# First raw-Bass version of the whole Hymba pool/conformer/PEER block: per-engine programs with hand-placed SBUF aliases, PSUM banks and semaphores

A Trainium2 kernel in raw Bass, reviewed for correctness before it was run.

## The reference

~~~python
import math
import jax, jax.numpy as jnp
from jax import lax
import numpy as np
D_MODEL = 2048
BATCH = 1
SEQ = 256
DEPTH = 1
N_META = 16
MIX_WIDTH = D_MODEL
POOL_WIDTH = MIX_WIDTH // 2
CONV_WIDTH = MIX_WIDTH - POOL_WIDTH
POOL_WINDOWS = (2, 4, 8, 16)
N_POOL_GROUPS = len(POOL_WINDOWS)
POOL_GROUP_DIM = POOL_WIDTH // N_POOL_GROUPS
CONV_HEADS = 8
CONV_KSIZE = 31
IN_WIDTH = POOL_WIDTH + 2 * CONV_WIDTH
PEER_HEADS = 8
PEER_NKEYS = 128
PEER_EXPERTS = PEER_NKEYS * PEER_NKEYS
PEER_QDIM = 256
PEER_HALF = PEER_QDIM // 2
PEER_TOPK = 16
PEER_ROWS = 16
RMS_EPS = 1e-6
LN_EPS = 1e-5
kernel_name = "hymba_pool_conformer_peer_block"
def rms_norm(x, g):
    xf = x.astype(jnp.float32)
    y = xf * lax.rsqrt(jnp.mean(xf * xf, axis=-1, keepdims=True) + RMS_EPS)
    return (y * g.astype(jnp.float32)).astype(x.dtype)
def layer_norm(x, g, b):
    xf = x.astype(jnp.float32)
    mu = jnp.mean(xf, axis=-1, keepdims=True)
    xc = xf - mu
    var = jnp.mean(xc * xc, axis=-1, keepdims=True)
    y = xc * lax.rsqrt(var + LN_EPS) * g.astype(jnp.float32) + b.astype(jnp.float32)
    return y.astype(x.dtype)
def causal_multiscale_pool(xp):
    T = xp.shape[1]
    xf = xp.astype(jnp.float32)
    c0 = jnp.concatenate([jnp.zeros_like(xf[:, :1]), jnp.cumsum(xf, axis=1)], axis=1)
    t = jnp.arange(T, dtype=jnp.int32)
    win = jnp.array(POOL_WINDOWS, dtype=jnp.int32)
    lo = jnp.maximum(t[:, None] + 1 - win[None, :], 0)
    g_idx = jnp.arange(N_POOL_GROUPS, dtype=jnp.int32)[None, :]
    window_sum = c0[:, 1:] - c0[:, lo, g_idx]
    count = (t[:, None] + 1 - lo).astype(jnp.float32)
    mean = window_sum / count[None, :, :, None]
    return (mean - xf).astype(xp.dtype)
def causal_depthwise_conv(x, w, b):
    C = x.shape[-1]
    K = w.shape[0]
    y = lax.conv_general_dilated(
        x, w[:, None, :], window_strides=(1,), padding=[(K - 1, 0)],
        dimension_numbers=("NWC", "WIO", "NWC"), feature_group_count=C)
    return y + b
def peer_ffn(xn, wq, keys, down, up):
    B, T, D = xn.shape
    q = (xn @ wq).reshape(B, T, PEER_HEADS, 2, PEER_HALF)
    s = jnp.einsum("bthpd,hpnd->bthpn", q, keys).astype(jnp.float32)
    sv, si = lax.top_k(s, PEER_TOPK)
    cand_score = (sv[..., 0, :, None] + sv[..., 1, None, :]).reshape(B, T, PEER_HEADS, PEER_TOPK * PEER_TOPK)
    cand_idx = (si[..., 0, :, None] * PEER_NKEYS + si[..., 1, None, :]).reshape(B, T, PEER_HEADS, PEER_TOPK * PEER_TOPK)
    top_score, pos = lax.top_k(cand_score, PEER_TOPK)
    expert_idx = jnp.take_along_axis(cand_idx, pos, axis=-1)
    gate = jax.nn.softmax(top_score, axis=-1).astype(xn.dtype)
    R = B * T
    nb = R // PEER_ROWS
    def block(args):
        xb, ib, gb = args
        u = jnp.take(down, ib, axis=0)
        hidden = jnp.einsum("rd,rhkd->rhk", xb, u)
        act = gb * jax.nn.gelu(hidden, approximate=False)
        v = jnp.take(up, ib, axis=0)
        return jnp.einsum("rhk,rhkd->rd", act, v)
    out = lax.map(block, (xn.reshape(nb, PEER_ROWS, D),
                          expert_idx.reshape(nb, PEER_ROWS, PEER_HEADS, PEER_TOPK),
                          gate.reshape(nb, PEER_ROWS, PEER_HEADS, PEER_TOPK)))
    return out.reshape(B, T, D)
def setup_inputs(seed: int = 0) -> dict:
    key = jax.random.key(seed)
    ks = jax.random.split(key, 20)
    f32 = jnp.float32
    D, L = D_MODEL, DEPTH
    def nrm(k, shape, scale):
        return jax.random.normal(k, shape, f32) * scale
    return {
        "x": nrm(ks[0], (BATCH, SEQ, D), 1.0),
        "meta_tokens": nrm(ks[1], (N_META, D), 1.0),
        "mix_norm_g": 1.0 + nrm(ks[2], (L, D), 0.02),
        "w_in": nrm(ks[3], (L, D, IN_WIDTH), D ** -0.5),
        "pool_w": nrm(ks[4], (L, N_POOL_GROUPS, POOL_GROUP_DIM, POOL_GROUP_DIM), POOL_GROUP_DIM ** -0.5),
        "pool_scale": 1.0 + nrm(ks[5], (L, POOL_WIDTH), 0.02),
        "conv_dw_w": nrm(ks[6], (L, CONV_KSIZE, CONV_WIDTH), CONV_KSIZE ** -0.5),
        "conv_dw_b": nrm(ks[7], (L, CONV_WIDTH), 0.02),
        "conv_ln_g": 1.0 + nrm(ks[8], (L, CONV_WIDTH), 0.02),
        "conv_ln_b": nrm(ks[9], (L, CONV_WIDTH), 0.02),
        "conv_pw_w": nrm(ks[10], (L, CONV_WIDTH, CONV_WIDTH), CONV_WIDTH ** -0.5),
        "conv_pw_b": nrm(ks[11], (L, CONV_WIDTH), 0.02),
        "w_out": nrm(ks[12], (L, MIX_WIDTH, D), MIX_WIDTH ** -0.5),
        "ffn_norm_g": 1.0 + nrm(ks[13], (L, D), 0.02),
        "peer_wq": nrm(ks[14], (L, D, PEER_HEADS * PEER_QDIM), D ** -0.5),
        "peer_keys": nrm(ks[15], (L, PEER_HEADS, 2, PEER_NKEYS, PEER_HALF), PEER_HALF ** -0.5),
        "peer_down": nrm(ks[16], (L, PEER_EXPERTS, D), D ** -0.5),
        "peer_up": nrm(ks[17], (L, PEER_EXPERTS, D), 0.5),
        "final_norm_g": 1.0 + nrm(ks[18], (D,), 0.02),
    }
def reference(x, meta_tokens, mix_norm_g, w_in, pool_w, pool_scale, conv_dw_w, conv_dw_b,
              conv_ln_g, conv_ln_b, conv_pw_w, conv_pw_b, w_out, ffn_norm_g, peer_wq,
              peer_keys, peer_down, peer_up, final_norm_g):
    B = x.shape[0]
    meta = jnp.broadcast_to(meta_tokens[None].astype(x.dtype), (B, N_META, D_MODEL))
    h = jnp.concatenate([meta, x], axis=1)
    T = h.shape[1]
    for l in range(DEPTH):
        hn = rms_norm(h, mix_norm_g[l])
        proj = hn @ w_in[l]
        xp = proj[..., :POOL_WIDTH]
        xa = proj[..., POOL_WIDTH:POOL_WIDTH + CONV_WIDTH]
        xg = proj[..., POOL_WIDTH + CONV_WIDTH:]
        pooled = causal_multiscale_pool(xp.reshape(B, T, N_POOL_GROUPS, POOL_GROUP_DIM))
        ya = jnp.einsum("btgc,gcd->btgd", pooled, pool_w[l]).reshape(B, T, POOL_WIDTH) * pool_scale[l]
        glu = xa * jax.nn.sigmoid(xg)
        cv = causal_depthwise_conv(glu, conv_dw_w[l], conv_dw_b[l])
        cv = jax.nn.silu(layer_norm(cv, conv_ln_g[l], conv_ln_b[l]))
        yb = cv @ conv_pw_w[l] + conv_pw_b[l]
        h = h + jnp.concatenate([ya, yb], axis=-1) @ w_out[l]
        h = h + peer_ffn(rms_norm(h, ffn_norm_g[l]), peer_wq[l], peer_keys[l], peer_down[l], peer_up[l])
    h = rms_norm(h, final_norm_g)
    return h[:, N_META:]
_drawn_inputs = setup_inputs
def setup_inputs(seed=0):
    import zlib
    import numpy as np
    out = dict(_drawn_inputs(seed))
    spreads = {}
    factors = {}
    for name, (base, spread) in spreads.items():
        noise = np.random.default_rng([zlib.crc32(name.encode()), seed]).standard_normal(out[name].shape)
        drawn = base * np.exp(spread * noise) if base else spread * noise
        out[name] = __import__('jax').numpy.asarray(drawn.astype(out[name].dtype))
    for name, factor in factors.items():
        out[name] = (out[name] * factor).astype(out[name].dtype)
    return out
~~~

## The kernel

A first version; none has passed the check yet.

The kernel computes the whole block on one core with one hand-synchronised program per engine. It streams weights through four raw slots and runs the front matmuls in fp32. The expert FFN becomes two dense products over all 16384 experts, with each operand split into high and low fp32r parts. Routing uses max8/max_index ranking, and one-hot matmuls build the gate matrix. Gating, gelu and weight splitting are interleaved so that PE, ACT and DVE stay busy, and early buffers share the space of the later `gated` tensor.

~~~python
from contextlib import ExitStack
import concourse.bass as bass
from concourse import mybir
P = 128
F32 = mybir.dt.float32
F32R = mybir.dt.float32r
U32 = mybir.dt.uint32
ALU = mybir.AluOpType
ACT = mybir.ActivationFunctionType
AX = mybir.AxisListType
D = 2048
KD = D // P
META, SEQ = 16, 256
T = META + SEQ
TT = SEQ // P
W = 1024
CT = W // P
TAPS = 31
PAD = TAPS - 1 - META
WINDOWS = (2, 4, 8, 16)
HEADS, TOPK, NKEYS = 8, 16, 128
SLOTS = HEADS * TOPK
RMS_EPS, LN_EPS = 1e-6, 1e-5
LOWEST = -3.4028235e38
CHUNK = 1024
PROJ_TILES = 3 * CT
C_PROJ = 2 * PROJ_TILES
C_PW = CT
C_POOL = 2
C_OUT = 2 * KD
C_WQ = 2 * KD
FRONT = C_PROJ + C_PW + C_POOL + C_OUT + C_WQ
RAW = 4
PIECE = CHUNK // 2
SPLIT = 4
UP0 = FRONT + 2 * NKEYS
HALF = NKEYS // 2
TOK = 4
PLAIN_TILES = 32
ROUTE_TILE = 24
CONV_OPS = TAPS + 1
RANK_OPS = 32
RANK_READ = 16
TAIL_OPS = 19
STEPS = SEQ // TOK
V_MIX, V_PS, V_DW, V_DB, V_LG, V_LB, V_PB, V_FFN = 0, 16, 24, 272, 280, 288, 296, 304
V_COLS = 320
def bass_hymba_peer_block(nc, hT_d, x_d, front_d, down_d, up_d, keys_d, vec_d, fg_d, out_d):
    spill_d = nc.dram_tensor("residual", (P, TT, D), F32, kind="Internal").ap()
    base = nc.sbuf_base + (-nc.sbuf_base) % 64
    top = [base]
    def at(name, shape, dt, offset):
        return nc.alloc_sbuf_tensor_at(name, shape, dt, offset=offset)
    def place(name, shape, dt):
        n = 4
        for s in shape[1:]:
            n *= s
        offset = top[0]
        top[0] += n + (-n) % 32
        return at(name, shape, dt, offset), offset
    gated, o_gated = place("gated", [P, NKEYS, SEQ], F32)
    raw, o_raw = place("raw", [P, RAW, CHUNK], F32)
    wh, _ = place("wh", [P, SPLIT, PIECE], F32R)
    wl, _ = place("wl", [P, SPLIT, PIECE], F32R)
    xh, o_xh = place("xh", [P, KD, SEQ], F32R)
    xl, o_xl = place("xl", [P, KD, SEQ], F32R)
    ident, _ = place("ident", [P, P], F32)
    iota, _ = place("iota", [P, P], F32)
    one_j, o_one = place("one_j", [P, 2, TOK, P], F32)
    one_i, _ = place("one_i", [P, 2, TOK, HALF], F32)
    gelu, _ = place("gelu", [P, 2, SEQ], F32)
    slot_t, _ = place("slot_t", [P, 3, SEQ], F32)
    small, _ = place("small", [P, 16], F32)
    assert top[0] <= nc.sbuf_usable_end, (top[0], nc.sbuf_usable_end)
    ah = at("ah", [P, 2, SEQ], F32R, o_one)
    al = at("al", [P, 2, SEQ], F32R, o_one + 2048)
    def early(name, shape, offset, dt=F32):
        return at(name, shape, dt, o_gated + offset)
    hn = early("hn", [P, KD, T], 0)
    glu = early("glu", [P, CT, PAD + T], 17408)
    cv = early("cv", [P, CT, SEQ], 26624)
    xp = early("xp", [P, CT, T], 34816)
    sum_a = early("sum_a", [P, CT, T], 43520)
    sum_b = early("sum_b", [P, CT, T], 52224)
    sig = early("sig", [P, 2, T], 60928)
    odd = early("odd", [P, SEQ], 63232)
    pooled = early("pooled", [P, CT, SEQ], 65536)
    y = early("y", [P, KD, SEQ], 73728)
    cv_sq = early("cv_sq", [P, CT, SEQ], 73728)
    act_cv = early("act_cv", [P, CT, SEQ], 90112)
    res = early("res", [P, TT, D], 98304)
    sq = early("sq", [P, 2, T], 114688)
    rstd1 = early("rstd1", [P, T], 116864)
    rstd2 = early("rstd2", [P, SEQ], 118016)
    vec = early("vec", [P, V_COLS], 119040)
    ones = early("ones", [P, P], 120320)
    junk = early("junk", [P, D], 120832)
    xn = early("xn", [P, TT, D], 0)
    xT = early("xT", [P, KD, SEQ], 17408)
    keys = early("keys", [P, 2 * HEADS, NKEYS], 65536)
    qT = early("qT", [P, 2, SEQ], 73728)
    sv = early("sv", [P, TT, HEADS, 2, TOPK], 75776)
    si_u = early("si_u", [P, TT, HEADS, 2, TOPK], 77824, U32)
    si = early("si", [P, TT, HEADS, 2, TOPK], 79872)
    left = early("left", [P, TT, NKEYS], 81920)
    cand = early("cand", [P, TT, TOPK * TOPK], 82944)
    cand_left = early("cand_left", [P, TT, TOPK * TOPK], 84992)
    topv = early("topv", [P, TT, HEADS, TOPK], 87040)
    pos = early("pos", [P, TT, HEADS, TOPK], 88064, U32)
    pos_u = early("pos_u", [P, 2, TT * SLOTS], 89088, U32)
    pos_f = early("pos_f", [P, 2, TT * SLOTS], 91136)
    route = early("route", [P, 3, TT, SLOTS], 93184)
    norm = early("norm", [P, 2, TT * HEADS], 96256)
    match = early("match", [P, SLOTS, TOPK], 120832)
    res2 = at("res2", [P, TT, D], F32, o_xl)
    fg = at("fg", [P, D], F32, o_xh)
    junk2 = at("junk2", [P, D], F32, o_xh + 8192)
    outb = at("outb", [P, TT, D], F32, o_raw)
    ctx = ExitStack()
    ps = ctx.enter_context(nc.psum_tensor("ps", [P, 8, 512], F32))
    def sem(name):
        return ctx.enter_context(nc.semaphore(name))
    s_hT = [sem(f"hT_loaded{g}") for g in range(4)]
    s_raw = [sem(f"raw_loaded{s}") for s in range(RAW)]
    s_vec, s_x, s_keys, s_fg, s_res2 = sem("vec_loaded"), sem("x_loaded"), sem("keys_loaded"), sem("fg_loaded"), sem("res2_loaded")
    s_spill, s_out = sem("residual_spilled"), sem("out_stored")
    ones_ready, iota_ready, pad_ready, ident_ready = sem("ones_ready"), sem("iota_ready"), sem("pad_ready"), sem("ident_ready")
    front_used, wh_ready, wl_ready, piece_used = sem("front_used"), sem("wh_ready"), sem("wl_ready"), sem("piece_used")
    sq_ready, sq_used, var1, std1, rs1, hn_ready = sem("sq_ready"), sem("sq_used"), sem("var1"), sem("std1"), sem("rs1"), sem("hn_ready")
    sig_ready, glu_ready, tap_done = sem("sig_ready"), sem("glu_ready"), sem("tap_done")
    mean_done, xc_ready, cvsq_ready, var_done = sem("mean_done"), sem("xc_ready"), sem("cvsq_ready"), sem("var_done")
    var2, std2, rs2, ln_ready, silu_ready = sem("var2"), sem("std2"), sem("rs2"), sem("ln_ready"), sem("silu_ready")
    xp_ready, pool_step, pooled_ready = sem("xp_ready"), sem("pool_step"), sem("pooled_ready")
    y_ready, res_ready = sem("y_ready"), sem("res_ready")
    ssq3, var3, std3, rs3, xn_ready = sem("ssq3"), sem("var3"), sem("std3"), sem("rs3"), sem("xn_ready")
    xT_ps, xT_ready, xh_ready, xl_ready = sem("xT_ps"), sem("xT_ready"), sem("xh_ready"), sem("xl_ready")
    q_ready, score_done, rank = sem("q_ready"), sem("score_done"), sem("rank")
    z_ready, e_ready, tail, route_ps, slot_ready = sem("z_ready"), sem("e_ready"), sem("tail"), sem("route_ps"), sem("slot_ready")
    gelu_ready, tile_ready = sem("gelu_ready"), sem("tile_ready")
    eq_ready, onehot_ready, g_done, g_read = sem("eq_ready"), sem("onehot_ready"), sem("g_done"), sem("g_read")
    ah_ready, al_ready = sem("ah_ready"), sem("al_ready")
    h3_ready, ssq4, var4, std4, rs4, fin = sem("h3_ready"), sem("ssq4"), sem("var4"), sem("std4"), sem("rs4"), sem("fin")
    block = ctx.enter_context(nc.Block())
    def chunk(table, index):
        return table[bass.ds(index, 1)].rearrange("a p f -> (a p) f")
    def loads(c):
        return 16 * (c // RAW + 1)
    def gated_tile(i):
        return gated[:, bass.ds(i, 1), :].rearrange("p a t -> p (a t)")
    def bcast(ap, count):
        return ap.rearrange("p (n o) -> p n o", o=1).broadcast_to((P, ap.shape[1], count))
    @block.sync
    def _(sp):
        for g in range(4):
            sp.dma_start(hn[:, 4 * g:4 * g + 4, :], hT_d[:, 4 * g:4 * g + 4, :]).then_inc(s_hT[g], 16)
            if g == 0:
                sp.dma_start(vec[:], vec_d).then_inc(s_vec, 16)
        for c in range(RAW):
            sp.dma_start(raw[:, c, :], chunk(front_d, c)).then_inc(s_raw[c], 16)
        sp.dma_start(res[:], x_d).then_inc(s_x, 16)
        groups = (C_PROJ + C_PW + C_POOL) // RAW
        with sp.Fori(1, groups) as it:
            for u in range(RAW):
                sp.wait_ge(front_used, it * RAW + (u + 1 - RAW))
                sp.dma_start(raw[:, u, :], chunk(front_d, it * RAW + u)).then_inc(s_raw[u], 16)
        for c in range(RAW * groups, RAW * groups + RAW):
            sp.wait_ge(front_used, c - RAW + 1)
            sp.dma_start(raw[:, c % RAW, :], chunk(front_d, c)).then_inc(s_raw[c % RAW], 16)
        sp.wait_ge(front_used, C_PROJ + C_PW + C_POOL)
        sp.dma_start(keys[:], keys_d).then_inc(s_keys, 16)
        with sp.Fori(groups + 1, FRONT // RAW) as it:
            for u in range(RAW):
                sp.wait_ge(front_used, it * RAW + (u + 1 - RAW))
                sp.dma_start(raw[:, u, :], chunk(front_d, it * RAW + u)).then_inc(s_raw[u], 16)
        for c in range(FRONT - FRONT % RAW, FRONT + RAW):
            table, first = (front_d, 0) if c < FRONT else (down_d, FRONT)
            sp.wait_ge(front_used, c - RAW + 1)
            sp.dma_start(raw[:, c % RAW, :], chunk(table, c - first)).then_inc(s_raw[c % RAW], 16)
        for table, first, skip in ((down_d, FRONT, 1), (up_d, UP0, 0)):
            with sp.Fori(skip, 2 * NKEYS // RAW) as it:
                for u in range(RAW):
                    slot = (first + u) % RAW
                    sp.wait_ge(wl_ready, it * (2 * RAW) + 2 * (first - FRONT + u - RAW) + 2)
                    sp.dma_start(raw[:, slot, :], chunk(table, it * RAW + u)).then_inc(s_raw[slot], 16)
        for t in range(TT):
            sp.wait_ge(fin, t + 1)
            sp.dma_start(out_d[t], outb[:, t, :]).then_inc(s_out, 16)
        sp.wait_ge(s_out, 16 * TT)
    @block.gpsimd
    def _(pool):
        nc.gpsimd.memset(ones[:], 1.0).then_inc(ones_ready, 1)
        nc.gpsimd.memset(glu[:, :, 0:PAD], 0.0).then_inc(pad_ready, 1)
        nc.gpsimd.iota(iota[:], [[1, P]], base=0, channel_multiplier=0,
                       allow_small_or_imprecise_dtypes=True).then_inc(iota_ready, 1)
        nc.gpsimd.iota(small[:, 0:1], [[0, 1]], base=0, channel_multiplier=1,
                       allow_small_or_imprecise_dtypes=True).then_inc(iota_ready, 1)
        step = 0
        for g, window in enumerate(WINDOWS):
            tiles = slice(2 * g, 2 * g + 2)
            pool.wait_ge(xp_ready, 2 * g + 2)
            src, span = xp, 1
            while span < window:
                dst = sum_b if src is sum_a else sum_a
                lo = 2 * span - 1
                nc.gpsimd.tensor_tensor(dst[:, tiles, lo:T], src[:, tiles, lo:T], src[:, tiles, lo - span:T - span],
                                        ALU.add).then_inc(pool_step, 1)
                step += 1
                pool.wait_ge(pool_step, step)
                src, span = dst, 2 * span
            dst = sum_b if src is sum_a else sum_a
            nc.gpsimd.tensor_scalar(dst[:, tiles, META:T], src[:, tiles, META:T], 1.0 / window, None,
                                    ALU.mult).then_inc(pool_step, 1)
            step += 1
            pool.wait_ge(pool_step, step)
            nc.gpsimd.tensor_tensor(pooled[:, tiles, :], dst[:, tiles, META:T], xp[:, tiles, META:T],
                                    ALU.subtract).then_inc(pooled_ready, 1)
        for k in range(KD):
            pool.wait_ge(xh_ready, k + 1)
            nc.gpsimd.tensor_tensor(xl[:, k, :], xT[:, k, :], xh[:, k, :].bitcast(F32), ALU.subtract).then_inc(xl_ready, 1)
    @block.scalar
    def _(act):
        for k in range(KD):
            if k % 4 == 0:
                act.wait_ge(s_hT[k // 4], 16)
            if k >= 2:
                act.wait_ge(sq_used, k - 1)
            nc.scalar.activation(sq[:, k % 2, :], hn[:, k, :], ACT.Square).then_inc(sq_ready, 1)
        act.wait_ge(var1, 1)
        nc.scalar.activation(rstd1[:], rstd1[:], ACT.Sqrt).then_inc(std1, 1)
        def glu_gate(c, u):
            act.wait_ge(front_used, c * 4 + 4)
            nc.scalar.activation(sig[:, u, :], ps[:, 2 * u + 1, 0:T], ACT.Sigmoid).then_inc(sig_ready, 1)
        for u in range(2):
            glu_gate(u, u)
        with act.Fori(1, CT // 2) as it:
            for u in range(2):
                act.wait_ge(glu_ready, it * 2 + (u - 1))
                glu_gate(it * 2 + u, u)
        def keep_xp(n):
            act.wait_ge(front_used, 2 * (2 * CT + n + 1))
            nc.scalar.activation(xp[:, n, :], ps[:, n % 4, 0:T], ACT.Copy).then_inc(xp_ready, 1)
        for n in range(4):
            keep_xp(n)
        act.wait_ge(xc_ready, 1)
        nc.scalar.activation(cv_sq[:], cv[:], ACT.Square).then_inc(cvsq_ready, 1)
        for n in range(4, 6):
            keep_xp(n)
        act.wait_ge(var2, 1)
        nc.scalar.activation(rstd2[:], rstd2[:], ACT.Sqrt).then_inc(std2, 1)
        act.wait_ge(ln_ready, 1)
        for k in range(CT):
            nc.scalar.activation(act_cv[:, k, :], cv[:, k, :], ACT.Silu, bias=vec[:, V_LB + k:V_LB + k + 1],
                                 scale=vec[:, V_LG + k:V_LG + k + 1]).then_inc(silu_ready, 1)
        for n in range(6, 8):
            keep_xp(n)
        for m in range(CT):
            act.wait_ge(front_used, C_PROJ + m + 1)
            nc.scalar.activation(y[:, CT + m, :], ps[:, m % 4, 0:SEQ], ACT.Identity,
                                 bias=vec[:, V_PB + m:V_PB + m + 1]).then_inc(y_ready, 1)
        for m in range(CT):
            act.wait_ge(front_used, C_PROJ + C_PW + m // 4 + 1)
            nc.scalar.activation(y[:, m, :], ps[:, m % 4, 0:SEQ], ACT.Copy,
                                 scale=vec[:, V_PS + m:V_PS + m + 1]).then_inc(y_ready, 1)
        for t in range(TT):
            act.wait_ge(res_ready, 4 + 2 * t + 2)
            if t:
                act.wait_ge(ssq3, t)
            nc.scalar.activation(junk[:], res[:, t, :], ACT.Square, accum_out=small[:, 2 + t:3 + t]).then_inc(ssq3, 1)
        act.wait_ge(var3, 1)
        nc.scalar.activation(small[:, 2:4], small[:, 2:4], ACT.Sqrt).then_inc(std3, 1)
        act.dma_start(spill_d, res[:]).then_inc(s_spill, 16)
        for k in range(KD):
            act.wait_ge(xT_ps, k + 1)
            nc.scalar.activation(xT[:, k, :], ps[:, k // 2, (k % 2) * SEQ:(k % 2) * SEQ + SEQ], ACT.Copy,
                                 scale=vec[:, V_FFN + k:V_FFN + k + 1]).then_inc(xT_ready, 1)
        act.wait_ge(xT_ready, KD)
        for k in range(KD):
            nc.scalar.activation(xh[:, k, :], xT[:, k, :], ACT.Copy).then_inc(xh_ready, 1)
        def query(n, u):
            act.wait_ge(front_used, n * 2 + (FRONT - C_WQ + 2))
            nc.scalar.activation(qT[:, u, :], ps[:, u, 0:SEQ], ACT.Copy).then_inc(q_ready, 1)
        for u in range(2):
            query(u, u)
        with act.Fori(1, HEADS) as it:
            for u in range(2):
                act.wait_ge(score_done, it * 2 + (u - 1))
                query(it * 2 + u, u)
        def high(first, it, u, reused=True):
            for part in range(4):
                c = first + 2 * u + part // 2
                act.wait_ge(s_raw[c % RAW], it * 16 + loads(c))
                if reused:
                    act.wait_ge(piece_used, it * 8 + (2 * (c - FRONT) + part % 2 - SPLIT + 1))
                nc.scalar.activation(wh[:, part, :], raw[:, c % RAW, (part % 2) * PIECE:(part % 2 + 1) * PIECE],
                                     ACT.Copy).then_inc(wh_ready, 1)
        def gelu_into(out, i, u):
            act.wait_ge(piece_used, i * 4 + 4)
            nc.scalar.activation(out, ps[:, u, 0:SEQ], ACT.Gelu).then_inc(gelu_ready, 1)
        high(FRONT, 0, 0, reused=False)
        act.wait_ge(z_ready, 1)
        nc.scalar.activation(route[:, 2], route[:, 2], ACT.Exp).then_inc(e_ready, 1)
        high(FRONT, 0, 1)
        act.wait_ge(s_spill, 16)
        gelu_into(gated_tile(0), 0, 0)
        def direct_tiles(lo, hi):
            with act.Fori(lo // 2, hi // 2) as it:
                for u in range(2):
                    high(FRONT, it, u)
                    gelu_into(gated_tile(it * 2 + (u - 1)), it * 2 + (u - 1), (u + 1) % 2)
        direct_tiles(2, ROUTE_TILE)
        act.wait_ge(route_ps, 1)
        for r in range(3):
            nc.scalar.activation(slot_t[:, r, :], ps[:, 4 + r, 0:SEQ], ACT.Copy).then_inc(slot_ready, 1)
        direct_tiles(ROUTE_TILE, HALF)
        high(FRONT, HALF // 2, 0)
        gelu_into(gated_tile(HALF - 1), HALF - 1, 1)
        for i in (HALF + 1, HALF + 2, HALF + 3):
            high(FRONT, i // 2, i % 2)
            if i > HALF + 2:
                act.wait_ge(tile_ready, i - HALF - 2)
            gelu_into(gelu[:, (i - 1) % 2, :], i - 1, (i - 1) % 2)
        with act.Fori(HALF // 2 + 2, NKEYS // 2) as it:
            for u in range(2):
                high(FRONT, it, u)
                act.wait_ge(tile_ready, it * 2 + (u - HALF - 2))
                gelu_into(gelu[:, (u + 1) % 2, :], it * 2 + (u - 1), (u + 1) % 2)
        def high_gated(i, u):
            nc.scalar.activation(ah[:, u, :], gated_tile(i), ACT.Copy).then_inc(ah_ready, 1)
        high(UP0, 0, 0)
        act.wait_ge(tile_ready, HALF - 2)
        gelu_into(gelu[:, 1, :], NKEYS - 1, 1)
        act.dma_start(res2[:], spill_d).then_inc(s_res2, 16)
        act.dma_start(fg[:], fg_d).then_inc(s_fg, 16)
        act.wait_ge(g_read, 2 * STEPS)
        for i in range(2):
            high_gated(i, i)
        high(UP0, 0, 1)
        act.wait_ge(tile_ready, NKEYS - HALF)
        high_gated(2, 0)
        with act.Fori(1, NKEYS // 2 - 1) as it:
            for u in range(2):
                high(UP0, it, u)
                high_gated(it * 2 + (u + 1), (u + 1) % 2)
        high(UP0, NKEYS // 2 - 1, 0)
        high_gated(NKEYS - 1, 1)
        high(UP0, NKEYS // 2 - 1, 1)
        for t in range(TT):
            act.wait_ge(h3_ready, 4 * t + 4)
            if t:
                act.wait_ge(ssq4, t)
            nc.scalar.activation(junk2[:], res2[:, t, :], ACT.Square, accum_out=small[:, 6 + t:7 + t]).then_inc(ssq4, 1)
            act.wait_ge(var4, t + 1)
            nc.scalar.activation(small[:, 6 + t:7 + t], small[:, 6 + t:7 + t], ACT.Sqrt).then_inc(std4, 1)
    @block.tensor
    def _(pe):
        matmul = nc.tensor.matmul
        pe.wait_ge(ones_ready, 1)
        for k in range(KD):
            pe.wait_ge(sq_ready, k + 1)
            matmul(ps[:, 4, 0:T], ones[:], sq[:, k % 2, :], start=(k == 0), stop=(k == KD - 1)).then_inc(sq_used, 1)
        def proj_tile(it, u, first=False):
            for half in range(2):
                c = 2 * u + half
                pe.wait_ge(s_raw[c % RAW], it * 32 + loads(c))
                for k in range(8):
                    kk = 8 * half + k
                    if first:
                        pe.wait_ge(hn_ready, kk + 1)
                    m = matmul(ps[:, u, 0:T], raw[:, c % RAW, k * P:(k + 1) * P], hn[:, kk, :],
                               start=(kk == 0), stop=(kk == KD - 1))
                m.then_inc(front_used, 1)
        for u in range(4):
            proj_tile(0, u, first=(u == 0))
        with pe.Fori(1, 2 * CT // 4) as it:
            for u in range(4):
                if u % 2 == 0:
                    pe.wait_ge(glu_ready, it * 2 + (u // 2 - 1))
                proj_tile(it, u)
        for u in range(4):
            if u % 2 == 0:
                pe.wait_ge(glu_ready, CT + u // 2 - 1)
            proj_tile(4, u)
        for k in range(CT):
            pe.wait_ge(tap_done, CONV_OPS * (k + 1))
            m = matmul(ps[:, 5, 0:SEQ], ones[:], cv[:, k, :], start=(k == 0), stop=(k == CT - 1))
        m.then_inc(mean_done, 1)
        for u in range(2):
            pe.wait_ge(xp_ready, u + 1)
            proj_tile(5, u)
        pe.wait_ge(cvsq_ready, 1)
        for k in range(CT):
            m = matmul(ps[:, 6, 0:SEQ], ones[:], cv_sq[:, k, :], start=(k == 0), stop=(k == CT - 1))
        m.then_inc(var_done, 1)
        for u in range(2, 4):
            pe.wait_ge(xp_ready, u + 1)
            proj_tile(5, u)
        for m in range(CT):
            c = C_PROJ + m
            pe.wait_ge(s_raw[c % RAW], loads(c))
            if m < 4:
                pe.wait_ge(xp_ready, 5 + m)
            else:
                pe.wait_ge(y_ready, m - 3)
            for k in range(CT):
                pe.wait_ge(silu_ready, k + 1)
                last = matmul(ps[:, m % 4, 0:SEQ], raw[:, c % RAW, k * P:(k + 1) * P], act_cv[:, k, :],
                              start=(k == 0), stop=(k == CT - 1))
            last.then_inc(front_used, 1)
        for q in range(C_POOL):
            c = C_PROJ + C_PW + q
            pe.wait_ge(s_raw[c % RAW], loads(c))
            for g in (2 * q, 2 * q + 1):
                pe.wait_ge(pooled_ready, g + 1)
                for d in range(2):
                    m = 2 * g + d
                    pe.wait_ge(y_ready, CT + m - 3)
                    for k in range(2):
                        block_at = ((g % 2 * 2 + d) * 2 + k) * P
                        last = matmul(ps[:, m % 4, 0:SEQ], raw[:, c % RAW, block_at:block_at + P],
                                      pooled[:, 2 * g + k, :], start=(k == 0), stop=(k == 1))
            last.then_inc(front_used, 1)
        for half in range(2):
            for n in range(KD):
                k = (n + CT) % KD
                c = C_PROJ + C_PW + C_POOL + half * KD + n
                pe.wait_ge(s_raw[c % RAW], loads(c))
                pe.wait_ge(y_ready, n + 1 if half == 0 else KD)
                for t in range(TT):
                    for w in range(2):
                        last = matmul(ps[:, 4 * (1 - half) + 2 * t + w, :], y[:, k, t * P:(t + 1) * P],
                                      raw[:, c % RAW, w * 512:(w + 1) * 512], start=(n == 0), stop=(n == KD - 1))
                last.then_inc(front_used, 1)
        pe.wait_ge(ident_ready, 1)
        for k in range(KD):
            for t in range(TT):
                pe.wait_ge(xn_ready, TT if k else t + 1)
                at_ = (k % 2) * SEQ + t * P
                last = nc.tensor.transpose(ps[:, k // 2, at_:at_ + P], xn[:, t, k * P:(k + 1) * P], ident[:])
            last.then_inc(xT_ps, 1)
        def query(it, v, first=False):
            for half in range(2):
                c = FRONT - C_WQ + 2 * v + half
                pe.wait_ge(s_raw[c % RAW], it * 32 + loads(c))
                if half == 0 and not (first and v < 2):
                    pe.wait_ge(q_ready, it * 4 + (v - 1))
                for k in range(8):
                    kk = 8 * half + k
                    if first and v == 0:
                        pe.wait_ge(xT_ready, max(kk + 1, 4))
                    m = matmul(ps[:, v % 2, 0:SEQ], raw[:, c % RAW, k * P:(k + 1) * P], xT[:, kk, :],
                               start=(kk == 0), stop=(kk == KD - 1))
                m.then_inc(front_used, 1)
        def scores(it, v, first=False):
            head, half = v // 2, v % 2
            pe.wait_ge(q_ready, it * 4 + (v + 1))
            if half == 0 and not first:
                pe.wait_ge(rank, it * (2 * RANK_OPS) + ((head - 2) * RANK_OPS + RANK_READ))
            for t in range(TT):
                at_ = (half * TT + t) * P
                key = keys[:, bass.ds(it * 4 + v, 1), :].rearrange("p a n -> p (a n)")
                m = matmul(ps[:, 2 + head % 2, at_:at_ + P], qT[:, half, t * P:(t + 1) * P], key, start=True, stop=True)
            m.then_inc(score_done, 1)
        query(0, 0, first=True)
        pe.wait_ge(s_keys, 16)
        for v in range(1, 4):
            query(0, v, first=True)
            scores(0, v - 1, first=True)
        with pe.Fori(1, HEADS // 2) as it:
            query(it, 0)
            scores(it - 1, 3)
            for v in range(1, 4):
                query(it, v)
                scores(it, v - 1)
        scores(HEADS // 2 - 1, 3)
        def down_tile(it, u, first=False):
            if not first:
                pe.wait_ge(gelu_ready, it * 2 + (u - 1))
            for part in range(4):
                pe.wait_ge(wl_ready, it * 8 + (4 * u + part + 1))
                for k in range(4):
                    kk = 4 * part + k
                    if first and u == 0:
                        pe.wait_ge(xl_ready, kk + 1)
                    cols = slice(k * P, (k + 1) * P)
                    matmul(ps[:, u, 0:SEQ], wh[:, part, cols], xh[:, kk, :], start=(kk == 0), stop=False)
                    matmul(ps[:, u, 0:SEQ], wh[:, part, cols], xl[:, kk, :], start=False, stop=False)
                    m = matmul(ps[:, u, 0:SEQ], wl[:, part, cols], xh[:, kk, :], start=False, stop=(kk == KD - 1))
                m.then_inc(piece_used, 1)
        def gate_step(s, u, first=False):
            if not first:
                pe.wait_ge(g_read, s - 1)
            pe.wait_ge(onehot_ready, s + 1)
            for n in range(TOK):
                m = matmul(ps[:, 2 + u, n * HALF:(n + 1) * HALF], one_j[:, u, n, :], one_i[:, u, n, :], start=True, stop=True)
            m.then_inc(g_done, 1)
        for u in range(2):
            down_tile(0, u, first=True)
        with pe.Fori(1, ROUTE_TILE // 2) as it:
            for u in range(2):
                down_tile(it, u)
        pe.wait_ge(tail, TAIL_OPS)
        for r in range(3):
            for t in range(TT):
                m = nc.tensor.transpose(ps[:, 4 + r, t * P:(t + 1) * P], route[:, r, t, :], ident[:])
        m.then_inc(route_ps, 1)
        with pe.Fori(ROUTE_TILE // 2, PLAIN_TILES // 2) as it:
            for u in range(2):
                down_tile(it, u)
        down_tile(PLAIN_TILES // 2, 0)
        for u in range(2):
            gate_step(u, u, first=True)
        down_tile(PLAIN_TILES // 2, 1)
        for u in range(2):
            gate_step(2 + u, u)
        with pe.Fori(PLAIN_TILES // 2 + 1, HALF // 2) as it:
            for u in range(2):
                down_tile(it, u)
                for v in range(2):
                    gate_step(it * 4 + (2 * u + v - 2 * PLAIN_TILES), v)
        with pe.Fori(HALF // 2, NKEYS // 2) as it:
            for u in range(2):
                down_tile(it, u)
                gate_step(it * 2 + u, u)
        def up_tile(it, u, start=False, stop=False):
            pe.wait_ge(al_ready, it * 2 + (u + 1))
            for part in range(4):
                pe.wait_ge(wl_ready, it * 8 + (4 * NKEYS + 4 * u + part + 1))
                for t in range(TT):
                    tok = slice(t * P, (t + 1) * P)
                    matmul(ps[:, 4 * t + part, :], ah[:, u, tok], wh[:, part, :], start=start, stop=False)
                    matmul(ps[:, 4 * t + part, :], ah[:, u, tok], wl[:, part, :], start=False, stop=False)
                    m = matmul(ps[:, 4 * t + part, :], al[:, u, tok], wh[:, part, :], start=False, stop=stop)
                m.then_inc(piece_used, 1)
        pe.wait_ge(gelu_ready, NKEYS)
        pe.wait_ge(g_read, 2 * STEPS)
        up_tile(0, 0, start=True)
        up_tile(0, 1)
        with pe.Fori(1, NKEYS // 2 - 1) as it:
            for u in range(2):
                up_tile(it, u)
        up_tile(NKEYS // 2 - 1, 0)
        up_tile(NKEYS // 2 - 1, 1, stop=True)
    @block.vector
    def _(dve):
        v_ = nc.vector
        dve.wait_ge(iota_ready, 2)
        v_.tensor_scalar(ident[:], iota[:], small[:, 0:1], None, ALU.is_equal).then_inc(ident_ready, 1)
        dve.wait_ge(sq_used, KD)
        v_.tensor_scalar(rstd1[:], ps[:, 4, 0:T], 1.0 / D, RMS_EPS, ALU.mult, ALU.add).then_inc(var1, 1)
        dve.wait_ge(std1, 1)
        v_.reciprocal(rstd1[:], rstd1[:]).then_inc(rs1, 1)
        dve.wait_ge(s_vec, 16)
        dve.wait_ge(rs1, 1)
        for k in range(KD):
            v_.scalar_tensor_tensor(out=hn[:, k, :], in0=hn[:, k, :], scalar=vec[:, V_MIX + k:V_MIX + k + 1], in1=rstd1[:],
                                    op0=ALU.mult, op1=ALU.mult).then_inc(hn_ready, 1)
        def conv_tile(c, u):
            dve.wait_ge(sig_ready, c + 1)
            v_.tensor_tensor(glu[:, bass.ds(c, 1), PAD:PAD + T].rearrange("p a t -> p (a t)"), ps[:, 2 * u, 0:T],
                             sig[:, u, :], ALU.mult).then_inc(glu_ready, 1)
            dve.wait_ge(glu_ready, c + 1)
            acc = cv[:, bass.ds(c, 1), :].rearrange("p a t -> p (a t)")
            for j in range(TAPS):
                x = glu[:, bass.ds(c, 1), j:j + SEQ].rearrange("p a t -> p (a t)")
                w = vec[:, bass.ds(c * TAPS + (V_DW + j), 1)]
                if j >= 2:
                    dve.wait_ge(tap_done, c * CONV_OPS + (j - 1))
                if j == 0:
                    ins = v_.tensor_scalar(acc, x, w, vec[:, bass.ds(c + V_DB, 1)], ALU.mult, ALU.add)
                elif j == 1:
                    ins = v_.tensor_scalar(odd[:], x, w, None, ALU.mult)
                else:
                    dst = odd[:] if j % 2 else acc
                    ins = v_.scalar_tensor_tensor(out=dst, in0=x, scalar=w, in1=dst, op0=ALU.mult, op1=ALU.add)
                ins.then_inc(tap_done, 1)
            dve.wait_ge(tap_done, c * CONV_OPS + TAPS)
            v_.tensor_tensor(acc, acc, odd[:], ALU.add).then_inc(tap_done, 1)
            dve.wait_ge(tap_done, c * CONV_OPS + CONV_OPS)
        dve.wait_ge(pad_ready, 1)
        with dve.Fori(0, CT // 2) as it:
            for u in range(2):
                conv_tile(it * 2 + u, u)
        dve.wait_ge(mean_done, 1)
        mean = ps[:, 5:6, 0:SEQ].broadcast_to((P, CT, SEQ))
        v_.scalar_tensor_tensor(out=cv[:], in0=mean, scalar=-1.0 / W, in1=cv[:], op0=ALU.mult, op1=ALU.add).then_inc(xc_ready, 1)
        dve.wait_ge(var_done, 1)
        v_.tensor_scalar(rstd2[:], ps[:, 6, 0:SEQ], 1.0 / W, LN_EPS, ALU.mult, ALU.add).then_inc(var2, 1)
        dve.wait_ge(std2, 1)
        v_.reciprocal(rstd2[:], rstd2[:]).then_inc(rs2, 1)
        dve.wait_ge(rs2, 1)
        v_.tensor_tensor(cv[:], cv[:], rstd2[:].rearrange("p (a t) -> p a t", a=1).broadcast_to((P, CT, SEQ)),
                         ALU.mult).then_inc(ln_ready, 1)
        dve.wait_ge(s_x, 16)
        for half in range(2):
            dve.wait_ge(front_used, C_PROJ + C_PW + C_POOL + (half + 1) * KD)
            for t in range(TT):
                for w in range(2):
                    part = res[:, t, half * 1024 + w * 512:half * 1024 + w * 512 + 512]
                    v_.tensor_tensor(part, part, ps[:, 4 * (1 - half) + 2 * t + w, :], ALU.add).then_inc(res_ready, 1)
        dve.wait_ge(ssq3, TT)
        v_.tensor_scalar(small[:, 2:4], small[:, 2:4], 1.0 / D, RMS_EPS, ALU.mult, ALU.add).then_inc(var3, 1)
        dve.wait_ge(std3, 1)
        v_.reciprocal(small[:, 2:4], small[:, 2:4]).then_inc(rs3, 1)
        dve.wait_ge(rs3, 1)
        for t in range(TT):
            v_.tensor_scalar(xn[:, t, :], res[:, t, :], small[:, 2 + t:3 + t], None, ALU.mult).then_inc(xn_ready, 1)
        done = [0]
        def ranked(ins):
            ins.then_inc(rank, 1)
            done[0] += 1
            if done[0] >= 2:
                dve.wait_ge(rank, done[0] - 1)
        def top16(values, indices, source, rest):
            for t in range(TT):
                ranked(v_.max(values(t)[:, 0:8], source(t)))
            for t in range(TT):
                ranked(v_.max_index(indices(t)[:, 0:8], values(t)[:, 0:8], source(t)))
            for t in range(TT):
                ranked(v_.match_replace(rest(t), values(t)[:, 0:8], source(t), LOWEST))
            for t in range(TT):
                ranked(v_.max(values(t)[:, 8:16], rest(t)))
            for t in range(TT):
                ranked(v_.max_index(indices(t)[:, 8:16], values(t)[:, 8:16], rest(t)))
        for h in range(HEADS):
            for half in range(2):
                dve.wait_ge(score_done, 2 * h + half + 1)
                top16(lambda t: sv[:, t, h, half, :], lambda t: si_u[:, t, h, half, :],
                      lambda t: ps[:, 2 + h % 2, (half * TT + t) * P:(half * TT + t + 1) * P], lambda t: left[:, t, :])
            for t in range(TT):
                first = bcast(sv[:, t, h, 0, :], TOPK)
                second = sv[:, t, h, 1:2, :].broadcast_to((P, TOPK, TOPK))
                ranked(v_.tensor_tensor(cand[:, t, :].rearrange("p (a b) -> p a b", a=TOPK), first, second, ALU.add))
            top16(lambda t: topv[:, t, h, :], lambda t: pos[:, t, h, :], lambda t: cand[:, t, :], lambda t: cand_left[:, t, :])
            assert done[0] == RANK_OPS * (h + 1)
        dve.wait_ge(rank, RANK_OPS * HEADS)
        def low(it, u, parts=range(4)):
            for part in parts:
                slot = (FRONT + 2 * u + part // 2) % RAW
                dve.wait_ge(wh_ready, it * 8 + (4 * u + part + 1))
                v_.tensor_tensor(wl[:, part, :], raw[:, slot, (part % 2) * PIECE:(part % 2 + 1) * PIECE],
                                 wh[:, part, :].bitcast(F32), ALU.subtract).then_inc(wl_ready, 1)
        steps = [0]
        def tailed(ins):
            ins.then_inc(tail, 1)
            steps[0] += 1
        flat = "p t h k -> p (t h k)"
        top = topv[:].rearrange("p t h k -> p (t h) k")
        exp_ = route[:, 2].rearrange("p t (h k) -> p (t h) k", h=HEADS)
        v_.tensor_tensor(exp_, top, top[:, :, 0:1].broadcast_to((P, TT * HEADS, TOPK)), ALU.subtract).then_inc(z_ready, 1)
        low(0, 0)
        tailed(v_.tensor_copy(si[:].rearrange("p t h c k -> p (t h c k)"), si_u[:].rearrange("p t h c k -> p (t h c k)")))
        tailed(v_.tensor_scalar(pos_u[:, 0, :], pos[:].rearrange(flat), 4, None, ALU.logical_shift_right))
        tailed(v_.tensor_scalar(pos_u[:, 1, :], pos[:].rearrange(flat), TOPK - 1, None, ALU.bitwise_and))
        low(0, 1)
        dve.wait_ge(tail, 3)
        tailed(v_.tensor_copy(pos_f[:], pos_u[:]))
        dve.wait_ge(e_ready, 1)
        tailed(v_.tensor_reduce(norm[:, 0, :], exp_, AX.X, ALU.add))
        low(1, 0)
        dve.wait_ge(tail, 5)
        tailed(v_.reciprocal(norm[:, 1, :], norm[:, 0, :]))
        low(1, 1)
        dve.wait_ge(tail, 6)
        tailed(v_.tensor_tensor(exp_, exp_, bcast(norm[:, 1, :], TOPK), ALU.mult))
        tile = 4
        for r in range(2):
            for t in range(TT):
                low(tile // 2, 0)
                dve.wait_ge(tail, steps[0])
                tailed(v_.tensor_tensor(match[:], bcast(pos_f[:, r, t * SLOTS:(t + 1) * SLOTS], TOPK),
                                        iota[:, 0:TOPK].rearrange("p (a n) -> p a n", a=1).broadcast_to((P, SLOTS, TOPK)),
                                        ALU.is_equal))
                low(tile // 2, 1)
                dve.wait_ge(tail, steps[0])
                by_head = match[:].rearrange("p (h k) n -> p h k n", h=HEADS)
                index = si[:, t, :, r:r + 1, :].broadcast_to((P, HEADS, TOPK, TOPK))
                tailed(v_.tensor_tensor(by_head, by_head, index, ALU.mult))
                low(tile // 2 + 1, 0)
                dve.wait_ge(tail, steps[0])
                tailed(v_.tensor_reduce(route[:, r, t, :], match[:], AX.X, ALU.add))
                low(tile // 2 + 1, 1)
                tile += 4
        assert steps[0] == TAIL_OPS and tile == 20
        def plain(lo, hi):
            with dve.Fori(lo // 2, hi // 2) as it:
                for u in range(2):
                    low(it, u)
        def onehots(s, u, half, first=False):
            if not first:
                dve.wait_ge(g_done, s - 1)
            tok = bass.ds((s - (STEPS if half == 0 else 0)) * TOK, TOK)
            iota_i = iota[:, half * HALF:(half + 1) * HALF].rearrange("p (a n) -> p a n", a=1).broadcast_to((P, TOK, HALF))
            iota_j = iota[:].rearrange("p (a n) -> p a n", a=1).broadcast_to((P, TOK, P))
            v_.tensor_tensor(one_i[:, u], iota_i, bcast(slot_t[:, 0, tok], HALF), ALU.is_equal).then_inc(eq_ready, 1)
            v_.tensor_tensor(one_j[:, u], iota_j, bcast(slot_t[:, 1, tok], P), ALU.is_equal).then_inc(eq_ready, 1)
            dve.wait_ge(eq_ready, s * 2 + 2)
            v_.tensor_tensor(one_i[:, u], one_i[:, u], bcast(slot_t[:, 2, tok], HALF), ALU.mult).then_inc(onehot_ready, 1)
        def take(s, u, half):
            dve.wait_ge(g_done, s + 1)
            dst = gated[:, half * HALF:(half + 1) * HALF, bass.ds((s - (STEPS if half == 0 else 0)) * TOK, TOK)]
            got = ps[:, 2 + u, 0:TOK * HALF].rearrange("p (t i) -> p i t", t=TOK)
            if half:
                v_.tensor_copy(dst, got).then_inc(g_read, 1)
            else:
                v_.tensor_tensor(dst, dst, got, ALU.mult).then_inc(g_read, 1)
        def meet(i, u):
            dve.wait_ge(gelu_ready, i + 1)
            v_.tensor_tensor(gated_tile(i), gated_tile(i), gelu[:, u, :], ALU.mult).then_inc(tile_ready, 1)
        plain(20, PLAIN_TILES)
        dve.wait_ge(slot_ready, 3)
        for i in (PLAIN_TILES, PLAIN_TILES + 1):
            for v in range(2):
                s = 2 * (i - PLAIN_TILES) + v
                low(i // 2, i % 2, (2 * v,))
                onehots(s, v, 1, first=(s < 2))
                low(i // 2, i % 2, (2 * v + 1,))
                if s:
                    take(s - 1, 1 - v, 1)
        with dve.Fori(PLAIN_TILES // 2 + 1, HALF // 2) as it:
            for u in range(2):
                for v in range(2):
                    s = it * 4 + (2 * u + v - 2 * PLAIN_TILES)
                    low(it, u, (2 * v,))
                    onehots(s, v, 1)
                    low(it, u, (2 * v + 1,))
                    take(s - 1, 1 - v, 1)
        low(HALF // 2, 0, (0, 1))
        onehots(STEPS, 0, 0)
        low(HALF // 2, 0, (2, 3))
        take(STEPS - 1, 1, 1)
        dve.wait_ge(gelu_ready, HALF)
        dve.wait_ge(g_read, STEPS)
        low(HALF // 2, 1, (0, 1))
        onehots(STEPS + 1, 1, 0)
        low(HALF // 2, 1, (2, 3))
        take(STEPS, 0, 0)
        meet(HALF, 0)
        with dve.Fori(HALF // 2 + 1, NKEYS // 2) as it:
            for u in range(2):
                low(it, u, (0, 1))
                onehots(it * 2 + u, u, 0)
                low(it, u, (2, 3))
                take(it * 2 + (u - 1), 1 - u, 0)
                meet(it * 2 + (u - 1), 1 - u)
        def low_gated(i, u):
            dve.wait_ge(ah_ready, i + 1)
            v_.tensor_tensor(al[:, u, :], gated_tile(i), ah[:, u, :].bitcast(F32), ALU.subtract).then_inc(al_ready, 1)
        half_up = NKEYS // 2
        low(half_up, 0)
        take(2 * STEPS - 1, 1, 0)
        meet(NKEYS - 1, 1)
        low_gated(0, 0)
        low_gated(1, 1)
        low(half_up, 1)
        low_gated(2, 0)
        with dve.Fori(1, NKEYS // 2 - 1) as it:
            for u in range(2):
                low(it + half_up, u)
                low_gated(it * 2 + (u + 1), (u + 1) % 2)
        low(2 * half_up - 1, 0)
        low_gated(NKEYS - 1, 1)
        low(2 * half_up - 1, 1)
        dve.wait_ge(s_res2, 16)
        dve.wait_ge(s_fg, 16)
        dve.wait_ge(piece_used, 8 * NKEYS)
        for t in range(TT):
            for w in range(4):
                part = res2[:, t, w * 512:(w + 1) * 512]
                v_.tensor_tensor(part, part, ps[:, 4 * t + w, :], ALU.add).then_inc(h3_ready, 1)
        for t in range(TT):
            dve.wait_ge(ssq4, t + 1)
            v_.tensor_scalar(small[:, 6 + t:7 + t], small[:, 6 + t:7 + t], 1.0 / D, RMS_EPS, ALU.mult, ALU.add).then_inc(var4, 1)
            dve.wait_ge(std4, t + 1)
            v_.reciprocal(small[:, 6 + t:7 + t], small[:, 6 + t:7 + t]).then_inc(rs4, 1)
            dve.wait_ge(rs4, t + 1)
            v_.scalar_tensor_tensor(out=outb[:, t, :], in0=res2[:, t, :], scalar=small[:, 6 + t:7 + t], in1=fg[:],
                                    op0=ALU.mult, op1=ALU.mult).then_inc(fin, 1)
    ctx.close()
def kernel(**inputs):
    import numpy as np
    import concourse.bacc as bacc
    from concourse.bass_utils import run_bass_kernel_spmd
    a = {k: np.asarray(v) for k, v in inputs.items()}
    def columns(v, n):
        return v.reshape(n, P).T
    def stationary(w):
        rows, cols = w.shape
        w = w.reshape(rows // (8 * P), 8, P, cols // P, P).transpose(3, 0, 2, 1, 4)
        return w.reshape(-1, P, CHUNK)
    h = np.concatenate([a["meta_tokens"], a["x"][0]], axis=0)
    w_in = a["w_in"][0]
    conv = w_in[:, W:].reshape(D, 2, CT, P).transpose(0, 2, 1, 3).reshape(D, 2 * W)
    w_in = np.concatenate([conv, w_in[:, :W]], axis=1)
    pool_w = a["pool_w"][0].reshape(2, 2, 2, P, 2, P).transpose(0, 3, 1, 4, 2, 5).reshape(2, P, CHUNK)
    w_out = a["w_out"][0].reshape(2, CT, P, 2, CHUNK)[::-1].transpose(3, 0, 1, 2, 4).reshape(-1, P, CHUNK)
    front = np.concatenate([stationary(w_in), stationary(a["conv_pw_w"][0]), pool_w, w_out, stationary(a["peer_wq"][0])])
    assert front.shape[0] == FRONT
    dw = a["conv_dw_w"][0].reshape(TAPS, CT, P).transpose(2, 1, 0).reshape(P, CT * TAPS)
    vec = np.concatenate([
        columns(a["mix_norm_g"][0], KD), columns(a["pool_scale"][0], CT), dw, columns(a["conv_dw_b"][0], CT),
        columns(a["conv_ln_g"][0], CT), columns(a["conv_ln_b"][0], CT), columns(a["conv_pw_b"][0], CT),
        columns(a["ffn_norm_g"][0], KD)], axis=1)
    arrays = {
        "hT": h.T.reshape(KD, P, T).transpose(1, 0, 2),
        "x": a["x"][0].reshape(TT, P, D).transpose(1, 0, 2),
        "front": front,
        "down": a["peer_down"][0].reshape(NKEYS, P, 2, 8, P).transpose(0, 2, 4, 3, 1).reshape(2 * NKEYS, P, CHUNK),
        "up": a["peer_up"][0].reshape(NKEYS, P, 2, CHUNK).transpose(0, 2, 1, 3).reshape(2 * NKEYS, P, CHUNK),
        "keys": a["peer_keys"][0].transpose(3, 0, 1, 2).reshape(P, 2 * HEADS, NKEYS),
        "vec": vec,
        "fg": np.broadcast_to(a["final_norm_g"], (P, D)),
    }
    arrays = {f"in_{k}": np.ascontiguousarray(v) for k, v in arrays.items()}
    nc = bacc.Bacc("TRN2", target_bir_lowering=False, num_devices=1)
    aps = [nc.dram_tensor(k, v.shape, mybir.dt.from_np(v.dtype), kind="ExternalInput").ap() for k, v in arrays.items()]
    out = nc.dram_tensor("out", (TT, P, D), F32, kind="ExternalOutput").ap()
    bass_hymba_peer_block(nc, *aps, out)
    r = run_bass_kernel_spmd(nc, [arrays], core_ids=[0])
    return r.results[0]["out"].reshape(1, SEQ, D)
~~~

## The check

The check is the build for the chip, then a run in the instruction-level simulator with its race detector on. The run must end, and the outputs must be finite and agree with the reference within bounds. The ways it can end:

A. it passes
B. a data race: two accesses to the same memory (SBUF, PSUM or DRAM) that nothing orders, a PSUM bank conflict among them
C. a semaphore race: a wait that different increments can meet, or an increment or clear that is not ordered with a wait and can change what the wait sees
D. deadlock or hang: instructions wait on each other for ever, whether the build finds the cycle, the simulator stops, or the run times out
E. NaN or inf turns up in an output or on the way
F. wrong values: finite, but they differ from the reference by more than the check allows
G. a read of memory that was never written or still holds another tile's data, or an access out of bounds
H. the build refuses the kernel: no space, an operand or instruction that the hardware rules do not allow, or a check of the builder such as low-precision accumulation
I. the chip stops the program with an error

## The review, before the run

**Space.** The `place` calls sum to 208,960 bytes per partition, under about 212,992 usable. The early offsets stay inside `gated`'s 131,072 bytes. `ah` and `al` exactly fill `one_j`.

**Weight ring.** FRONT = 122.
- The front loops wait `front_used >= c-3`, which is the last reader of the slot.
- The down and up loops wait for `wl_ready` of the chunk four earlier. `wl` itself waits for `wh_ready`, so both readers have finished.
- `loads(c)` gives 16·(c//4+1), with 32 per 8-chunk trip and 16 per 4-chunk trip. This matches.
- `piece_used >= p-3` protects `wh`, and `wl` through it.

**Conv, pool and norms.**
- PAD = 14 makes tap j read `j:j+SEQ`, and the last index is 286, the row length.
- `tap_done` counts 32 per tile, and op j waits for op j-2.
- Pool sums start at 2·span-1, at most 15, below META, so nothing unwritten is read and the count equals the window.
- The `glu_ready`, `xp_ready` and `y_ready` waits cover reuse of banks 0-3.
- The `w_out` reversal matches `k = (n + CT) % KD`.

**Routing.**
- `top16` is 10 ops, so a head is 20+2+10 = 32. Scores are last read at op 16, which equals RANK_READ.
- The two-behind `rank` wait suits the alternation over t.
- Tail ops total 7+12 = 19, and `tile` ends at 20.

**Gate pipeline.**
- Steps 0-63 fill the upper half and 64-127 multiply the lower half.
- `g_done >= s-1`, `g_read >= s-1` and `onehot_ready >= s+1` agree with two buffers.
- At tile n, ACT needs `tile_ready >= n-66`, which is `meet(n-3)`. DVE has already issued it, so no cycle was found.
- Before lower-half takes begin, `gelu_ready >= 64` holds. Before `meet`, `g_read >= 64` holds.

**Late aliases.**
- `res` is overwritten only after `s_spill` reaches DVE through `slot_ready`.
- `xT` is overwritten after `xl_ready` reaches ACT through `piece_used`.
- `res2` and `fg` land after `gelu_into` for tile 127 has waited for all 512 down pieces.
- `outb` lands after every raw read.
- No two SBUF accesses to the same bytes were found unordered.

**Numerics and layout.** The down, up, keys and pool_w permutations were worked through and fit. The three-product split keeps nearly fp32 accuracy. Gelu is the exact form. No unwritten read was found.

**PSUM by bank.** Most of the code gives each engine its own bank, for example `4 * (1 - half)` for the output projection. Two places order accesses only by column.

1. Transposes write `ps[:, k // 2, at_:at_ + P]`, so k=0 and k=1 share bank 0.
   - ACT waits `act.wait_ge(xT_ps, k + 1)` and, after k=0, copies columns 0-255 of bank 0.
   - PE goes straight on to k=1 and writes columns 256-511 of the same bank, in the same four quadrants. Its only waits are on `ident_ready` and `xn_ready`, both already met.
   - Nothing orders the read and the write, and they should overlap in time. The same holds for every even k, so eight banks are exposed.
   - The first query's `max(kk + 1, 4)` protects banks 0 and 1 from later query writes. It does nothing between the transposes themselves.

2. `scores` puts both halves of a head in `ps[:, 2 + head % 2, ...]`.
   - The `rank` wait applies only at `half == 0`.
   - DVE starts reading half 0 at `score_done >= 2h+1` while PE may write half 1. The intervening query may separate them in time, but no semaphore does.

The Trainium skill's PSUM page says a TensorE write and a ScalarE or VectorE access to one bank and quadrant must be kept apart even at disjoint columns, and that guarding by address is insufficient. Both places break that. The transpose-to-ACT hand-off comes first and deserves the least trust. The remaining doubt is whether the detector tracks PSUM by bank or by byte. By bytes the code looks clean.

Smaller risks are register-addressed `[P,1]` scalars in `conv_tile`, and fp32r outputs from GpSimd, if the builder refuses either.

Chances: A 34%, B 48%, C 2%, D 3%, E 1%, F 4%, G 2%, H 5%, I 1%.

Forecast: B

## The result

The version failed with a data race.

~~~text
PsumBankConflict: PSUM bank conflict (core 0): Activation READ(ps) and the earlier PE WRITE(ps) both use PSUM bank 0, partitions 0-31, and nothing orders them: the earlier instruction is PE instruction #628 and engine Activation is only synchronized with PE instructions through #626. Two engines may not access one 2048-byte PSUM bank within the same 32-partition quadrant at the same time, reads included and whether or not their bytes overlap (here partitions 0-127 on PE and 0-127 on Activation): the bank is one single-ported RAM per partition and the hardware does not arbitrate. On trn2 the NEFF runs to completion and NRT reports TRAINIUM_NC_ERROR_TYPE_PSUM_COLLISION (NRT_EXEC_COMPLETED_WITH_ERR, code 1004), a colliding read can return corrupted data and a colliding Activation or DVE write is mostly dropped; measured for every pairing of a PE write, an Activation read or write and a DVE read or write in one block, clean across quadrants and across banks. Order the two with a semaphore wait, or put them on different banks. (neuron-cc's scheduler fences such pairs, in a pass concourse does not run; Tile serializes the accesses to each PSUM bank.)
Prior Instruction I-1851 :  PE Matmult wait:S[xn_ready]>=2 out=[dt.float32@ps_set+384:[[4096, 128], [1, 128]]] in=[dt.float32@ident_55_set:[[128, 128], [1, 128]], dt.float32@xn_83_set+2176:[[4096, 128], [1, 128]]] start_tensor_calc=True stop_tensor_calc=True is_transpose=True tile_size=(128, 128) tile_position=(0, 0)  update:S[xT_ps]++1
Current Instruction I-543 : ACT Activation wait:S[xT_ps]>=1 out=[dt.float32@xT_84_set:[[4096, 128], [1, 256]]] in=[dt.float32@ps_set:[[4096, 128], [1, 256]], 0, dt.float32@vec_80_set+304:[[320, 128], [1, 1]], 0] func=ActivationFunctionType.Copy  update:S[xT_ready]++1
~~~

## The repair

A later version passed the same check. Against the failing version:

~~~diff
--- before.py
+++ after.py
@@ -40,7 +40,7 @@
 ROUTE_TILE = 24
 CONV_OPS = TAPS + 1
 RANK_OPS = 32
-RANK_READ = 16
+RANK_READ = (6, 16)
 TAIL_OPS = 19
 STEPS = SEQ // TOK
 V_MIX, V_PS, V_DW, V_DB, V_LG, V_LB, V_PB, V_FFN = 0, 16, 24, 272, 280, 288, 296, 304
@@ -270,7 +270,7 @@
         nc.scalar.activation(small[:, 2:4], small[:, 2:4], ACT.Sqrt).then_inc(std3, 1)
         act.dma_start(spill_d, res[:]).then_inc(s_spill, 16)
         for k in range(KD):
-            act.wait_ge(xT_ps, k + 1)
+            act.wait_ge(xT_ps, k - k % 2 + 2)
             nc.scalar.activation(xT[:, k, :], ps[:, k // 2, (k % 2) * SEQ:(k % 2) * SEQ + SEQ], ACT.Copy,
                                  scale=vec[:, V_FFN + k:V_FFN + k + 1]).then_inc(xT_ready, 1)
         act.wait_ge(xT_ready, KD)
@@ -453,24 +453,26 @@
         def scores(it, v, first=False):
             head, half = v // 2, v % 2
             pe.wait_ge(q_ready, it * 4 + (v + 1))
-            if half == 0 and not first:
-                pe.wait_ge(rank, it * (2 * RANK_OPS) + ((head - 2) * RANK_OPS + RANK_READ))
-            for t in range(TT):
-                at_ = (half * TT + t) * P
+            if not first:
+                pe.wait_ge(rank, it * (2 * RANK_OPS) + ((head - 2) * RANK_OPS + RANK_READ[half]))
+            for t in range(TT):
                 key = keys[:, bass.ds(it * 4 + v, 1), :].rearrange("p a n -> p (a n)")
-                m = matmul(ps[:, 2 + head % 2, at_:at_ + P], qT[:, half, t * P:(t + 1) * P], key, start=True, stop=True)
+                m = matmul(ps[:, 2 + v, t * P:(t + 1) * P], qT[:, half, t * P:(t + 1) * P], key, start=True, stop=True)
             m.then_inc(score_done, 1)
         query(0, 0, first=True)
         pe.wait_ge(s_keys, 16)
         for v in range(1, 4):
             query(0, v, first=True)
             scores(0, v - 1, first=True)
-        with pe.Fori(1, HEADS // 2) as it:
+        def queries(it, first=False):
             query(it, 0)
-            scores(it - 1, 3)
+            scores(it - 1, 3, first=first)
             for v in range(1, 4):
                 query(it, v)
                 scores(it, v - 1)
+        queries(1, first=True)
+        with pe.Fori(2, HEADS // 2) as it:
+            queries(it)
         scores(HEADS // 2 - 1, 3)
         def down_tile(it, u, first=False):
             if not first:
@@ -625,7 +627,7 @@
             for half in range(2):
                 dve.wait_ge(score_done, 2 * h + half + 1)
                 top16(lambda t: sv[:, t, h, half, :], lambda t: si_u[:, t, h, half, :],
-                      lambda t: ps[:, 2 + h % 2, (half * TT + t) * P:(half * TT + t + 1) * P], lambda t: left[:, t, :])
+                      lambda t: ps[:, 2 + h % 2 * 2 + half, t * P:(t + 1) * P], lambda t: left[:, t, :])
             for t in range(TT):
                 first = bcast(sv[:, t, h, 0, :], TOPK)
                 second = sv[:, t, h, 1:2, :].broadcast_to((P, TOPK, TOPK))
~~~

## Which parts matter

Each of these was run through the same check:

- only the part of the repair at lines 273 to 273 (from `act.wait_ge(xT_ps, k + 1)`) of the failing version: failed with a data race ("PsumBankConflict: PSUM bank conflict (core 0): PE WRITE(ps) and the earlier DVE READ(ps) both use PSUM bank 2, partitions 0-31, and nothing orders them: the earlier instruction is DVE instruction #305 and engine PE is only synchronized with DVE instructions through #299. Two engines may not access one 2048-byte PSUM bank within the same 32-partition quadrant at the same time, reads included and whether or not their bytes overlap (here partitions 0-127 on DVE and 0-127 on PE): the bank is one single-ported RAM per partition and the hardware does not arbit")
- only the part of the repair at lines 468 to 470 (from `with pe.Fori(1, HEADS // 2) as it:`) of the failing version: failed with a data race, as before
- only the part of the repair at lines 628 to 628 (from `lambda t: ps[:, 2 + h % 2, (half * TT + t) * P:(half * TT + t + 1) * P`) of the failing version: failed with a data race, as before
- the repair without its part at lines 273 to 273 (from `act.wait_ge(xT_ps, k + 1)`) of the failing version: failed with a data race, as before
- the repair without its part at lines 474 to 474 (from `scores(HEADS // 2 - 1, 3)`) of the failing version: deadlocked ("DeadlockException: Deadlock detected! / simulate(): machine quiescent with 18 timeline(s) still parked — deadlock: /   core 0 I-2009: parked on SemWait { wait: SyncWait { sync_type: semaphore, id: 155, ant_name: Some("q_ready"), wait_mode: sem_ge_imm, wait_value: Some(16), wait_reg: None }, receive_overhead_ns: 12 }")
- the repair without its part at lines 628 to 628 (from `lambda t: ps[:, 2 + h % 2, (half * TT + t) * P:(half * TT + t + 1) * P`) of the failing version: failed with a data race ("PsumBankConflict: PSUM bank conflict (core 0): PE WRITE(ps) and the earlier DVE READ(ps) both use PSUM bank 2, partitions 0-31, and nothing orders them: the earlier instruction is DVE instruction #315 and engine PE is only synchronized with DVE instructions through #305. Two engines may not access one 2048-byte PSUM bank within the same 32-partition quadrant at the same time, reads included and whether or not their bytes overlap (here partitions 0-127 on DVE and 0-127 on PE): the bank is one single-ported RAM per partition and the hardware does not arbit")

## Why

**The fault.** PE writes the 32 transposes of `xn` with `at_ = (k % 2) * SEQ + t * P` into `ps[:, k // 2, at_:at_ + P]`. Two values of `k` therefore share one bank: `k = 0` fills columns 0-255 of bank 0, and `k = 1` fills columns 256-511. `xT_ps` rises by one after each `k`, on the `t = 1` transpose. ACT waits `act.wait_ge(xT_ps, k + 1)`, so its copy for `k = 0` may start when only the first half of the bank is finished. PE has no wait on ACT in that loop and goes straight on to `k = 1` in the same bank.

**The message fits.** The PE instruction writes `ps_set+384` from `xn_83_set+2176`. Column 384 is 256 + 128, and 2176 is 2048 + 128, so this is `k = 1`, `t = 1`. The ACT instruction reads 256 columns from the start of bank 0 after `S[xT_ps]>=1`, which is `k = 0`. ACT is synchronised through PE #626 and the conflicting write is #628. The increment for `k = 0` sits two transposes before the one at `k = 1`, `t = 1`. The bytes are disjoint, but bank and quadrants are the same. The same shape holds for every even `k`.

**The first repair.** `act.wait_ge(xT_ps, k - k % 2 + 2)` gives 2, 2, 4, 4, up to 16, so ACT reads a bank only after both of its halves are written. This orders the accesses and is a real cure. The repair without this line failed as before, so it is necessary. This line alone exposed a second, separate conflict.

**The second fault.** `scores` put both halves of a head into bank `2 + head % 2`, and the `rank` wait applied only at `half == 0`. DVE reads half 0 from `score_done >= 2 * h + 1`, while PE may write half 1 into the same bank. That run names DVE #305, with PE synchronised through #299. If #299 is the second `xn` op, #305 is the sixth `rank` op, the last one to read half 0 of head 0 from PSUM.

The repair gives each half its own bank, `2 + v`, on PE, and DVE reads `2 + h % 2 * 2 + half`. Each bank is next used by the same half two heads later, so `RANK_READ = (6, 16)` is right: three DVE reads per half for two values of `t` end at op 6, and half 1 ends at 10 + 6 = 16.

With the DVE line left out, DVE still read half 1 from the old bank while PE waited only for `rank` 6. The detector named #315 against #305, which is op 16 against op 6. The two sides must change together.

**The peeled trip.** `queries(1, first=True)` exists because `scores` now waits in both halves. For `scores(it - 1, 3)` at `it = 1` the value would be -32 + 16 = -16. That call is the first use of its bank by `scores`, so no `rank` wait is needed there. What a negative wait would do is not run.

The deadlock run is a product of splitting the edit. `queries` was defined but never called, so PE issued four queries. It then came, in code order, to the final `scores`, which waits `q_ready >= 3 * 4 + 4 = 16`. ACT was left waiting for the queries that PE never issued, so `q_ready` could not reach 16.

**Not settled.** The `RANK_READ` constant and the edit inside `scores` were not run apart from the rest. A smaller second repair would leave the banks alone and have DVE wait `score_done >= 2 * h + 2` before both halves (not run).

## On a chip

Yes, it can do harm where the two accesses overlap in time. The Trainium skill's page "PSUM — Partial Sum Buffer" and the tool's message say that the hardware does not arbitrate, that the run ends with status 1004, and that a colliding read, here ACT's copy into `xT`, can return corrupted data even at disjoint columns. How often they would overlap in this kernel is not shown.

## The review in hindsight

The review was right. The deciding step was to re-examine PSUM by bank instead of by column: "PE goes straight on to k=1 and writes columns 256-511 of the same bank, in the same four quadrants." It named the exact pair the tool reported first, and said that the fault repeats for every even `k`.

It also named the second conflict, in `scores`, with its cause: the `rank` wait only at `half == 0`. The run with only the first line repaired confirmed that.

The one real flaw is the residual doubt, "whether the detector tracks PSUM by bank or by byte", which left 34% on a pass. The review had itself cited the PSUM page's rule that disjoint columns of one bank and quadrant still collide. By that rule the two places were already faults.

## What to carry to other kernels

When two producer steps share one PSUM bank, count the consumer's wait for the whole bank, not for the columns it reads. Follow the producer past its increment: if its next write lands in the same bank and quadrants, and neither the reader waits for that write nor the write waits for the reader, the two conflict even when their bytes are disjoint. When a bank layout changes, move writer, reader and reuse waits together, and look for a second pair of the same shape, since each racing run shown here reported one conflict.
